# Hybrid attention-recurrent layer with mixture of experts and gated per-layer embedding

A Trainium2 kernel in Tile, and a series of changes to it. Each change is traced through the code, then its result is given.

The kernel runs one layer over 256 tokens: attention heads and a recurrent branch feed an output projection, then a router picks experts for each token, and a gated embedding is added at the end. Most weights stream by DMA from SP into tiles of 8 KiB per partition in `ring`, `ring2` and `ring3`, and the deque `slots` says which pool serves the next tile. In the expert part PE gathers tokens with `sel01`, `copies` cuts out each round's rows on DVE or Activation, `stage1` multiplies them, and `finish` generators, advanced one segment per `step()`, scale the rows and write `store`. Then `down`, `scatter` and the `gate_step` generators produce the output blocks while `slot_split` prepares the last gate weights. SP, PE, DVE and Activation keep the code order under `tc.manual_schedule`, and Tile's slot waits and semaphores order the engines against each other.

## The inputs

The reference program's inputs, by name, type and shape:

~~~text
x: float32 [1, 256, 2048]
p: float32 [1, 1, 256, 256]
mix_norm: float32 [1, 2048]
w_in: float32 [1, 2048, 5128]
b_forget: float32 [1, 8]
q_norm: float32 [1, 128]
k_norm: float32 [1, 128]
conv_w: float32 [1, 4, 1024]
conv_b: float32 [1, 1024]
w_rec_gate: float32 [1, 8, 128, 128]
b_rec_gate: float32 [1, 1024]
w_in_gate: float32 [1, 8, 128, 128]
b_in_gate: float32 [1, 1024]
lru_lambda: float32 [1, 1024]
w_out: float32 [1, 2048, 2048]
ffn_norm: float32 [1, 2048]
w_router_group: float32 [1, 2048, 4]
w_router_expert: float32 [1, 2048, 32]
w_expert_gate: float32 [1, 32, 2048, 256]
w_expert_up: float32 [1, 32, 2048, 256]
w_expert_down: float32 [1, 32, 256, 2048]
ple_norm: float32 [1, 2048]
w_ple_gate: float32 [1, 2048, 2048]
w_ple_up: float32 [1, 256, 2048]
~~~

## The kernel

This version passes the check below. Parts that the changes do not touch are left out, as marked.

~~~python
from collections import deque
from contextlib import ExitStack
import concourse.bass as bass
import concourse.tile as tile
from concourse import bass_utils, mybir
from concourse.bass import ds, ts
from concourse.masks import make_identity
from concourse._compat import with_exitstack
F32 = mybir.dt.float32
F32R = mybir.dt.float32r
BF16 = mybir.dt.bfloat16
I32 = mybir.dt.int32
U32 = mybir.dt.uint32
AF = mybir.ActivationFunctionType
ALU = mybir.AluOpType
AX = mybir.AxisListType
PSUM = bass.MemoryType.PSUM
P = 128
S = 256
D = 2048
KT = D // P
NH = 8
DH = 128
NE = 32
CAP = 64
EPS = 1e-6
RING = 6
RING2 = 4
RING3 = 7
NEG = 1e30
WARM = 12
LIGHT = 32
HEAVY = 4
ROUNDS = tuple((128 * r, 64, (2 * r, 2 * r + 1)) for r in range(HEAVY // 2)) + tuple(
    (64 * HEAVY + 32 * (j - HEAVY), LIGHT, tuple(range(j, j + 4))) for j in range(HEAVY, NE, 4))
SLOTS = 128 * len(ROUNDS)
BLOCKS = ((0, 512), (512, 512), (1024, 512), (1536, 512))
FIXED = 4
STAGE1 = tuple((CAP, (j, j + 1)) for j in range(0, FIXED + HEAVY, 2)) + tuple(
    (LIGHT, tuple(range(j, j + 4))) for j in range(FIXED + HEAVY, NE, 4))
EARLY = (((3, 0),), ((2, 1), (3, 1)))
# ... lines 42 to 55 left out
def hymba_layer_kernel(ctx, tc, x, xT, gains, w_in, w_f, rnn_v, w_gates, qk_g, b_f, w_out,
# ... lines 57 to 59 left out
    const = ctx.enter_context(tc.tile_pool(name="const", bufs=1))
    ring = ctx.enter_context(tc.tile_pool(name="ring", bufs=RING))
    psum1 = ExitStack()
    acc = psum1.enter_context(tc.tile_pool(name="acc", bufs=4, space=PSUM))
    tps = psum1.enter_context(tc.tile_pool(name="tps", bufs=4, space=PSUM))
    slots = deque([ring] * RING)
    def slot():
        pool = slots.popleft()
        slots.append(pool)
        return pool.tile([P, 2048], F32, tag="w", name="wchunk")
    def chunk(src):
        t = slot()[:, :src.shape[1]]
        nc.sync.dma_start(t, src)
        return t
    def bank(pool, tag):
        return pool.tile([P, 512], F32, tag=tag, name=tag)
    gain_sb = const.tile([P, 3, KT], F32, name="gain_sb")
    nc.scalar.dma_start(gain_sb, gains)
    rnnv = const.tile([P, 8, 8], F32, name="rnnv")
    nc.scalar.dma_start(rnnv, rnn_v)
    qkg = const.tile([P, 2], F32, name="qkg")
    nc.scalar.dma_start(qkg, qk_g)
    bf_sb = const.tile([96, 1], F32, name="bf_sb")
    nc.scalar.dma_start(bf_sb, b_f)
    h = const.tile([P, 2, D], F32, name="h")
# ... lines 85 to 87 left out
    prep = ctx.enter_context(tc.tile_pool(name="prep", bufs=4, side="right"))
    rx_pool = phase1.enter_context(tc.tile_pool(name="mixp", bufs=1, side="right"))
    xstack = ExitStack()
    xpool = xstack.enter_context(tc.tile_pool(name="xpool", bufs=1))
    w1 = ExitStack()
    wk = w1.enter_context(tc.tile_pool(name="wk", bufs=1, side="right"))
    xh = [xpool.tile([P, 4, S], F32R, name=f"xh{c}") for c in range(4)]
    xl = [xpool.tile([P, 4, S], F32R, name=f"xl{c}") for c in range(4)]
# ... lines 96 to 111 left out
    def X(kt):
        return xh[kt // 4][:, kt % 4, :], xl[kt // 4][:, kt % 4, :]
    mh = rx_pool.tile([P, KT, S], F32R, name="mh")
    ml = rx_pool.tile([P, KT, S], F32R, name="ml")
    ident = const.tile([P, P], F32, name="ident")
    make_identity(nc, ident)
    ones = const.tile([P, P], F32, name="ones")
    nc.vector.memset(ones, 1.0)
    copied = const.tile([P, 1], F32, name="copied")
# ... lines 121 to 125 left out
    tri = const.tile([P, P], F32, name="tri")
    nc.gpsimd.memset(tri, 0.0)
    nc.gpsimd.affine_select(tri, tri, [[-1, P]], ALU.is_ge, NEG, base=0, channel_multiplier=1)
    mhalf = const.tile([P, 16], F32, name="mhalf")
    nc.gpsimd.memset(mhalf, -0.5)
    wg = wk.tile([P, 2, 8, P], F32, name="wg")
    def rsqrt_mean(dst, src, n, cnt):
        nc.gpsimd.tensor_scalar(dst, src, 1.0 / cnt, EPS, ALU.mult, ALU.add)
        nc.gpsimd.tensor_tensor(dst, dst, mhalf[:, :n], ALU.pow)
    WB = 12
    rstd = const.tile([P, 2], F32, name="rstd")
    rbc = wk.tile([P, S], F32, name="rbc")
    def load_x():
        for tb in range(2):
            nc.sync.dma_start(h[:, tb, :], x[tb * P:(tb + 1) * P, :])
        ss = wk.tile([P, 2], F32, name="ss")
        for tb in range(2):
            junk = wk.tile([P, D], BF16, tag="v", name="junk", bufs=2)
# ... lines 144 to 146 left out
        for tb in range(2):
            dg = wk.tile([P, P], F32, tag="w2", name="dg", bufs=WB)
# ... lines 149 to 151 left out
    def split_unit(raw):
        uh = prep.tile([P, 512], F32R, tag="uh", name="uh")
        ul = prep.tile([P, 512], F32R, tag="ul", name="ul")
        with tc.high_priority():
            nc.scalar.activation(uh, raw, AF.Copy)
            nc.vector.tensor_tensor(ul, raw, uh.bitcast(F32), ALU.subtract)
        return uh, ul
# ... lines 159 to 197 left out
    sp8 = wk.tile([P, 2, 8], F32, name="sp8")
    def rnn_const():
        lam = rnnv[:, 7, :]
        e = wk.tile([P, 8], F32, name="sp_e")
        nc.scalar.activation(e, lam, AF.Abs)
        nc.scalar.activation(e, e, AF.Exp, scale=-1.0)
        l1 = wk.tile([P, 8], F32, name="sp_l")
        log1p_exp_neg(nc, lambda nm: wk.tile([P, 8], F32, name=nm), l1, e)
        m = wk.tile([P, 8], F32, name="sp_m")
        nc.vector.tensor_scalar(m, lam, -1.0, 0.0, ALU.mult, ALU.max)
        nc.vector.tensor_tensor(m, m, l1, ALU.add)
        nc.vector.tensor_scalar(sp8[:, 0, :], m, 8.0, None, ALU.mult)
        nc.vector.tensor_scalar(sp8[:, 1, :], m, -8.0, None, ALU.mult)
    def w2(nm):
        return wk.tile([P, 2, S], F32, tag="w2", name=nm, bufs=WB)
    def rnn_half(n0, px, pg):
        rb = rbc[:, None, :].to_broadcast([P, 2, S])
        zs, ys = [], []
        for j in range(2):
            rxp = wk.tile([P, 2, S + 4], F32, tag="rxp", name="rxp", bufs=2)
# ... lines 218 to 271 left out
    cT = wk.tile([P, 2, NH], F32, name="cT")
    c3 = wk.tile([96, S], BF16, name="c3")
    sel = wk.tile([96, NH, P], BF16, name="sel")
    def forget():
        wfr = wk.tile([P, KT, NH], F32, tag="w2", name="wfr", bufs=WB)
        nc.scalar.dma_start(wfr, w_f)
        wf = wk.tile([P, KT, 2, NH], F32R, tag="w2", name="wf", bufs=WB)
        nc.scalar.activation(wf[:, :, 0, :], wfr, AF.Copy)
        nc.vector.tensor_tensor(wf[:, :, 1, :], wfr, wf[:, :, 0, :].bitcast(F32), ALU.subtract)
        fold8 = wk.tile([16, NH], F32, name="fold8")
        nc.vector.tensor_tensor(fold8, ident[0:16, 0:NH], ident[0:16, NH:16], ALU.add)
        sel8 = wk.tile([96, NH], F32, name="sel8")
# ... lines 284 to 290 left out
        fs = wk.tile([16, S], F32, tag="w2", name="fs", bufs=WB)
        nc.vector.tensor_tensor(fs, ps[0:16, :S], rbc[0:16, :], ALU.mult)
        fw = wk.tile([16, 12, NH], F32, tag="w2", name="fw", bufs=WB)
# ... lines 294 to 297 left out
        z, e, l1, c_sb = [wk.tile([96, S], F32, tag="w2", name=nm, bufs=WB) for nm in ("fz", "fe", "fl", "c_sb")]
# ... lines 299 to 301 left out
        log1p_exp_neg(nc, lambda nm: wk.tile([96, S], F32, tag="w2", name=nm, bufs=WB), l1, e)
# ... lines 303 to 316 left out
    gqk = wk.tile([P, 1], F32, name="gqk")
    def normed(ps, nm):
        ss = wk.tile([P, 2, 4], F32, tag="qss", name="qss", bufs=2)
        for tb in range(2):
            for hh in range(4):
                jk = wk.tile([P, P], BF16, tag="jk", name="jk", bufs=2)
                nc.scalar.activation(jk, ps[tb][:, hh * P:(hh + 1) * P], AF.Square, scale=rstd[:, tb:tb + 1],
                                     accum_out=ss[:, tb, hh:hh + 1])
        sc = wk.tile([P, 2, 4], F32, tag="qsc", name="qsc", bufs=2)
# ... lines 326 to 328 left out
        for hh in range(4):
            o = wk.tile([P, 2, P], F32, tag="qkn", name=nm, bufs=8)
# ... lines 331 to 334 left out
    def evac_v(ps):
        v = wk.tile([P, 2, 512], F32, tag="v", name="v", bufs=2)
        for tb in range(2):
            nc.scalar.activation(v[:, tb, :], ps[tb], AF.Copy, scale=rstd[:, tb:tb + 1])
        return v
    def attention(hd, qn, kn, v):
# ... lines 341 to 346 left out
        qkT = wk.tile([P, 4, P], F32, tag="qkT", name="qkT", bufs=2)
# ... lines 348 to 351 left out
        csm = wk.tile([P, 3, P], F32, tag="csm", name="csm", bufs=2)
# ... lines 353 to 359 left out
        pr = wk.tile([P, 3, P], F32, tag="pr", name="pr", bufs=2)
# ... lines 361 to 363 left out
        mx = wk.tile([P, 6], F32, tag="mx", name="mx", bufs=2)
# ... lines 365 to 374 left out
        pT = wk.tile([P, 3 * P], F32, tag="pT", name="pT", bufs=2)
# ... lines 376 to 415 left out
    def w_out_evac(nh, ps):
        for n in range(2):
            for tb in range(2):
                hs = h[:, tb, (2 * nh + n) * 512:(2 * nh + n + 1) * 512]
                nc.vector.tensor_tensor(hs, hs, ps[2 * tb + n], ALU.add)
    xstack.close()
    const2 = ctx.enter_context(tc.tile_pool(name="const2", bufs=1, reuse_waits="tile"))
    rank_bc = const2.tile([P, 2, NE], F32, name="rank_bc")
    row0 = const2.tile([P, NE], F32, name="row0")
    offi = const2.tile([P, FIXED], I32, name="offi")
    ku = const2.tile([P, NE], F32, name="ku")
    place = const2.tile([P, 3, NE], I32, name="place")
    sorted_id = const2.tile([P, NE], I32, name="sorted_id")
    slot_id = const2.tile([P, len(ROUNDS)], F32, name="slot_id")
    dest = const2.tile([P, 2, 2, 2], F32, name="dest")
    ids = const2.tile([P, NE], I32, name="ids")
    starts = const2.tile([P, NE], I32, name="starts")
    wr = const2.tile([P, 2, 2, 2], F32, name="wr")
    scat8 = const2.tile([P, S], F32R, name="scat8")
    sort_t = tri.rearrange("p (a e) -> p a e", a=4)
    cap_t = rnnv.rearrange("p a b -> p (a b)").rearrange("p (a e) -> p a e", a=2)
    overn = const2.tile([P, 1], I32, name="overn")
    off = const2.tile([P, NE], F32, name="off")
    iota = const2.tile([P, P], F32, name="iota")
    pos01 = const2.tile([P, 2, 2], F32, name="pos01")
    ring2 = ctx.enter_context(tc.tile_pool(name="ring2", bufs=RING2, reuse_waits="tile"))
# ... lines 442 to 448 left out
    ring3 = r3.enter_context(tc.tile_pool(name="ring3", bufs=RING3, reuse_waits="tile"))
    slots.extend([ring3] * RING3)
    rt = phase1.enter_context(tc.tile_pool(name="rt", bufs=1, side="right", reuse_waits="tile"))
    wrt = rt.tile([P, KT, 36], F32, name="wrt")
# ... lines 453 to 456 left out
    grp = rt.tile([P, 4, 8], F32, name="grp")
    nc.gpsimd.iota(grp, [[1, 4], [0, 8]], base=0, channel_multiplier=0, allow_small_or_imprecise_dtypes=True)
    lower = rt.tile([P, P], BF16, name="lower")
    nc.gpsimd.memset(lower, 1.0)
    nc.gpsimd.affine_select(lower, lower, [[1, P]], ALU.is_gt, 0.0, base=0, channel_multiplier=-1)
    ones_bf = rt.tile([P, P], BF16, name="ones_bf")
    nc.gpsimd.memset(ones_bf, 1.0)
    fold = rt.tile([P, 36], F32, name="fold")
    nc.vector.tensor_tensor(fold, ident[:, 0:36], ident[:, 64:100], ALU.add)
    lgs = rt.tile([P, S], F32, name="lgs")
    nc.gpsimd.memset(lgs, 0.0)
    ss2 = rt.tile([P, 2, 4], F32, name="ss2")
    w_out_steps(0, ps0, range(8))
    w_out_evac(0, ps0)
    def router_chunk(n, lg):
        hT = rt.tile([P, 4, S], F32, tag="hT", name="hT", bufs=2)
# ... lines 473 to 489 left out
        for tb in range(2):
            jk = rt.tile([P, 512], BF16, tag="rjk", name="rjk", bufs=2)
            nc.scalar.activation(jk, h[:, tb, n * 512:(n + 1) * 512], AF.Square, accum_out=ss2[:, tb, n:n + 1])
    def w_out_n(n, steps, ps):
        for st in steps:
            w = chunk(w_out[1, 4 * (n - 2) + st])
            for j in range(4):
                k = korder[4 * st + j]
                uh, ul = split_unit(w[:, j * 512:(j + 1) * 512])
                for tb in range(2):
                    c = slice(tb * P, (tb + 1) * P)
                    nc.tensor.matmul(ps[tb], mh[:, k, c], uh, start=st + j == 0, stop=False)
                    nc.tensor.matmul(ps[tb], mh[:, k, c], ul, start=False, stop=False)
                    nc.tensor.matmul(ps[tb], ml[:, k, c], uh, start=False, stop=st == 3 and j == 3)
    def w_out_n_evac(n, ps):
        for tb in range(2):
            hs = h[:, tb, n * 512:(n + 1) * 512]
            nc.vector.tensor_tensor(hs, hs, ps[tb], ALU.add)
# ... lines 508 to 522 left out
    def split_h(n):
        for tb in range(2):
            a = prep.tile([P, 512], F32R, tag="uh", name="hh")
            b = prep.tile([P, 512], F32R, tag="ul", name="hl")
            hs = h[:, tb, n * 512:(n + 1) * 512]
            nc.scalar.activation(a, hs, AF.Copy)
            nc.gpsimd.tensor_tensor(b, hs, a.bitcast(F32), ALU.subtract)
            hsplit.append((a, b))
    rstd2 = const2.tile([P, 2], F32, name="rstd2")
# ... lines 532 to 537 left out
    def keep_warm(src, cnt):
        ps = bank(acc, "acc")
        for _ in range(cnt):
            nc.tensor.matmul(ps[:, :P], ident, src, start=True, stop=True)
# ... lines 542 to 545 left out
    g8 = const2.tile([P, 2, 8], F32, name="g8")
    nc.gpsimd.memset(g8, -NEG)
    e32 = rt.tile([P, 2, NE], F32, name="e32")
    oh = const2.tile([P, 2, 2, NE], F32, name="oh")
    asg = const2.tile([P, 2, NE], BF16, name="asg")
    mg = const2.tile([P, 2, 8], F32, name="mg")
    me = const2.tile([P, 2, 8], F32, name="me")
    ig = rt.tile([P, 2, 8], U32, name="ig")
    ie = rt.tile([P, 2, 8], U32, name="ie")
    fi = const2.tile([P, 1], F32, name="fi")
    gm = const2.tile([P, 2, NE], F32, name="gm")
    gn = const2.tile([P, 2, NE], F32, name="gn")
    wt = const2.tile([P, 2, 8], F32, name="wt")
# ... lines 559 to 580 left out
    pos = rt.tile([P, 2, NE], F32, name="pos")
# ... lines 582 to 589 left out
    pj = rt.tile([P, 2, 2, NE], F32, name="pj")
# ... lines 591 to 593 left out
    skey = const2.tile([P, 3, NE], F32, name="skey")
    rks = const2.tile([P, 2, NE], F32, name="rks")
    cns = const2.tile([P, NE], F32, name="cns")
# ... lines 597 to 614 left out
    def by_rank_rest():
# ... lines 616 to 625 left out
        cmp = srt.tile([P, 2, NE * FIXED], F32, tag="cmp", name="few")
# ... lines 627 to 643 left out
    def token_weights():
        nc.vector.tensor_tensor(wt[:, :, 0:1], me[:, :, 1:2], me[:, :, 0:1], ALU.subtract)
        nc.vector.tensor_tensor(g8[:, :, 0:4], g8[:, :, 0:4], mg[:, :, 0:1].to_broadcast([P, 2, 4]), ALU.subtract)
        for tb in range(2):
            r = rstd2[:, tb:tb + 1]
            nc.scalar.activation(wt[:, tb, 1:2], wt[:, tb, 0:1], AF.Exp, scale=r)
            nc.scalar.activation(g8[:, tb, 4:8], g8[:, tb, 0:4], AF.Exp, scale=r, accum_out=wt[:, tb, 2:3])
        nc.vector.tensor_scalar(gn, asg, -1000.0, 1000.0, ALU.mult, ALU.add)
        nc.vector.tensor_tensor(rank_bc, gn, rks, ALU.add)
    def token_weights_rest():
        nc.vector.scalar_tensor_tensor(wt[:, :, 3:4], wt[:, :, 1:2], 1.0, wt[:, :, 2:3], ALU.add, ALU.mult)
        nc.vector.reciprocal(wt[:, :, 3:4], wt[:, :, 3:4])
        nc.vector.tensor_tensor(wt[:, :, 4:5], wt[:, :, 3:4], wt[:, :, 1:2], ALU.mult)
        for tb in range(2):
            nc.vector.tensor_scalar(gm[:, tb, :], oh[:, tb, 0, :], wt[:, tb, 3:4], None, ALU.mult)
            nc.vector.scalar_tensor_tensor(gm[:, tb, :], oh[:, tb, 1, :], wt[:, tb, 4:5], gm[:, tb, :], ALU.mult, ALU.add)
            for k in range(2):
                nc.vector.tensor_scalar(wr[:, tb, k, 0:1], wt[:, tb, 3 + k:4 + k], rstd2[:, tb:tb + 1], None, ALU.mult)
                nc.vector.tensor_copy(wr[:, tb, k, 1:2], rstd2[:, tb:tb + 1])
    def by_count():
# ... lines 664 to 667 left out
        cmp = srt.tile(wide, BF16, tag="cmp", name="cmp")
        ohd = srt.tile([P, 2, NE], F32, name="ohd")
        ord1, base1, cap1 = skey[:, 1, :], skey[:, 2, :], asg[:, 0, :]
        def dests(n, cap, start):
            nc.vector.tensor_tensor(gn, rks, cap[:, None, :].to_broadcast(two), ALU.is_ge)
            nc.vector.scalar_tensor_tensor(gn, gn, 4000.0, rks, ALU.mult, ALU.add)
            nc.vector.tensor_tensor(gn, gn, start[:, None, :].to_broadcast(two), ALU.add)
            for tb in range(2):
                nc.vector.tensor_tensor(ohd, oh[:, tb, :, :], gn[:, tb:tb + 1, :].to_broadcast(two), ALU.mult)
                nc.vector.tensor_reduce(dest[:, n, tb, :], ohd, AX.X, ALU.add)
# ... lines 678 to 705 left out
        cmp = srt.tile(wide, BF16, tag="cmp", name="cmp")
# ... lines 707 to 712 left out
        over = srt.tile(wide, BF16, tag="cmp", name="over")[:, 0:4, :]
# ... lines 714 to 717 left out
    def scatter_map():
        slots.remove(ring3)
        held = ring3.tile([P, 8, S], F32R, tag="w", name="held")
# ... lines 721 to 723 left out
        for k in range(2):
            for tb in range(2):
                dg = mw.tile([P, P], F32, tag="q", name="dg")
                nc.vector.tensor_scalar(dg, ident, dest[:, 1, tb, k:k + 1], None, ALU.mult)
                nc.tensor.matmul(pt[:, (2 * k + tb) * P:(2 * k + tb + 1) * P], ones, dg, start=True, stop=True)
        rows = srt.tile([P, 2, S], F32, tag="cmp", name="rows")
# ... lines 730 to 737 left out
    dram = ctx.enter_context(tc.tile_pool(name="dram", bufs=1, space=bass.MemoryType.DRAM))
    h1 = dram.tile([P, 2, D], F32, name="h1")
# ... lines 740 to 743 left out
    mw = moe.enter_context(tc.tile_pool(name="mw", bufs=2, side="right", reuse_waits="tile"))
    gath = ExitStack()
    xsp = gath.enter_context(tc.tile_pool(name="xsp", bufs=1, side="right", reuse_waits="tile"))
    ahead, gates, gate_pools = {}, [], []
    xsT = [xsp.tile([P, 2, 512], F32, name=f"xsT{g}") for g in range(2)]
    with ExitStack() as early:
        for i, keys in enumerate(EARLY):
            pool = early.enter_context(tc.tile_pool(name=f"early{i}", bufs=len(keys), side="right", reuse_waits="tile"))
            for key in keys:
                ahead[key] = pool.tile([P, 2048], F32, tag="w", name="wchunk")
# ... lines 754 to 757 left out
        for src in (w_pu[0], w_pu[1], w_pg[0][0], w_pg[0][1]):
            gates.append(chunk(src))
            gate_pools.append(slots.pop())
        for e, q in sum(EARLY, ()):
            nc.sync.dma_start(ahead[e, q], w_gu[e, q])
    g = 2
    for i, keys in enumerate(EARLY):
        pool = gath.enter_context(tc.tile_pool(name=f"xsp{i}", bufs=1, side="right", reuse_waits="tile"))
        xsT += [pool.tile([P, 2, 512], F32, name=f"xsT{g + k}") for k in range(2 * len(keys))]
        g += 2 * len(keys)
    srt = gath.enter_context(tc.tile_pool(name="srt", bufs=1, side="right", reuse_waits="tile"))
    p_s1, p_y, p_o, p_t = [moe.enter_context(tc.tile_pool(name=n, bufs=2, space=PSUM, reuse_waits="tile"))
# ... lines 770 to 772 left out
    sel01 = [xsp.tile([P, 512], F32R, name=f"sel01{tb}") for tb in range(2)]
    def select(half):
        if half:
            nc.vector.tensor_scalar(pos01, pos01, -float(S), None, ALU.add)
        for tb in range(2):
            sl = sel01[tb][:, half * S:(half + 1) * S]
            nc.vector.tensor_scalar(sl, iota256, pos01[:, tb, 0:1], None, ALU.is_equal)
            nc.vector.scalar_tensor_tensor(sl, iota256, pos01[:, tb, 1:2], sl.bitcast(F32), ALU.is_equal, ALU.add)
    select(0)
    def split_for(i):
        if i % 2 == 1 and i < 13:
            split_h((i + 3) // 2 % 4)
    def gather(i):
        half, g = divmod(i, 8)
        ps = bank(p_t, "t") if g % 2 == 0 else bank(p_o, "o")
        cols = slice(half * S, (half + 1) * S)
        for j in range(2):
            c = slice(((2 * g + j) % 4) * P, ((2 * g + j) % 4 + 1) * P)
            for tb in range(2):
                a, b = hsplit[2 * (i // 2) + tb]
                nc.tensor.matmul(ps[:, j * S:(j + 1) * S], a[:, c], sel01[tb][:, cols], start=tb == 0, stop=False)
                nc.tensor.matmul(ps[:, j * S:(j + 1) * S], b[:, c], sel01[tb][:, cols], start=False, stop=tb == 1)
        return ps
    def evacuate(i, ps):
        half, g = divmod(i, 8)
        cols = slice(half * S, (half + 1) * S)
        for j in range(2):
            gn_ = gain_sb[:, 1, 2 * g + j:2 * g + j + 1]
            if j == 0:
                nc.scalar.activation(xsT[g][:, j, cols], ps[:, j * S:(j + 1) * S], AF.Copy, scale=gn_)
            else:
                nc.vector.tensor_scalar(xsT[g][:, j, cols], ps[:, j * S:(j + 1) * S], gn_, None, ALU.mult)
    def engine_of(r):
        return nc.scalar if r in (1, 3) else nc.vector
    def offsets(r):
        width, who = STAGE1[r]
        eng = engine_of(r)
        if r < FIXED // 2:
            return [eng.value_load(offi[0:1, u:u + 1], min_val=0, max_val=CAP * (FIXED - 1)) for u in who]
        return [eng.value_load(starts[0:1, u:u + 1], min_val=0, max_val=512 - width) for u in who]
    def copies(r, g, offs):
        width = STAGE1[r][0]
        xs = xsp.tile([P, 2, P], F32, tag="xs", name="xs", bufs=4)
        for i, o in enumerate(offs):
            to, src = xs[:, :, i * width:(i + 1) * width], xsT[g][:, :, ds(o, width)]
            if engine_of(r) is nc.scalar:
                nc.scalar.activation(to, src, AF.Copy)
            else:
                nc.vector.tensor_copy(to, src)
        return xs
    def stage1(r, g, xs, ws, s1):
        width = STAGE1[r][0]
        for j in range(2):
            kt = 2 * g + j
            for i, w in enumerate(ws):
                k = (kt % 4) * 512
                nc.tensor.matmul(s1[i * width:(i + 1) * width, :], xs[:, j, i * width:(i + 1) * width], w[:, k:k + 512],
                                 start=kt == 0, stop=kt == KT - 1)
    def slot_masks(r):
        masks = []
        for tb in range(2):
            q = mw.tile([P, 2, P], F32, tag="q", name="q")
            d = mw.tile([P, 2], F32, tag="d", name="d")
            nc.gpsimd.tensor_scalar(d, dest[:, 0, tb, :], float(-P * r), None, ALU.add)
            for k in range(2):
                nc.gpsimd.tensor_scalar(q[:, k, :], iota, d[:, k:k + 1], None, ALU.is_equal)
            masks.append(q)
        return masks
    def slot_scalars(masks):
        pt = bank(p_t, "t")
        for tb, q in enumerate(masks):
            for k in range(2):
                nc.tensor.matmul(pt[:, 0:2], q[:, k, :], wr[:, tb, k, :], start=tb + k == 0, stop=tb + k == 2)
        sc = mw.tile([P, 2], F32, tag="sc", name="sc")
        nc.vector.tensor_copy(sc, pt[:, 0:2])
        return sc
    store, scat = [], []
    def hold(p):
        if p == 0:
            for f in range(2):
                slots.remove(ring3)
                store.append(ring3.tile([P, 2048], F32, tag="w", name="store")[:, :SLOTS + LIGHT])
    def finish(r, masks):
        width, who = STAGE1[r]
        s1 = banks.pop(r)
        sc = slot_scalars(masks)
        sg = mw.tile([P, 256], F32, tag="sg", name="sg", bufs=1)
        nc.scalar.activation(sg, s1[:, 0:256], AF.Silu, scale=sc[:, 1:2])
        yield
        hid = mw.tile([P, 256], F32, tag="hid", name="hid")
        nc.vector.scalar_tensor_tensor(hid, s1[:, 256:512], sc[:, 0:1], sg, ALU.mult, ALU.mult)
        pt = bank(p_t, "t")
        for f in range(2):
            nc.tensor.transpose(pt[:, f * P:(f + 1) * P], hid[:, f * P:(f + 1) * P], ident)
        yield
        for i, u in enumerate(who):
            at = [nc.scalar.value_load(place[0:1, k, u:u + 1], min_val=0, max_val=m)
                  for k, m in enumerate((LIGHT, SLOTS - LIGHT, SLOTS)) if width == CAP or k == 1]
            for f in range(2):
                part = pt[:, f * P + i * width:f * P + (i + 1) * width]
                if width == CAP:
                    nc.scalar.activation(store[f][:, ds(at[1], LIGHT)], part[:, ds(at[0], LIGHT)], AF.Copy)
                    nc.scalar.activation(store[f][:, ds(at[2], LIGHT)], part[:, LIGHT:], AF.Copy)
                else:
                    nc.scalar.activation(store[f][:, ds(at[0], LIGHT)], part, AF.Copy)
            yield
    def down(r, b):
        c0, cn = BLOCKS[b]
        first, width, who = ROUNDS[r]
        per = 1024 // cn
        y = bank(p_y, "y")
        ws = []
        for i, j in enumerate(who):
            if i % per == 0:
                both = slot()[:, :2 * cn * min(per, len(who))].rearrange("p (i f) -> p i f", f=2 * cn)
            ex = nc.sync.value_load(sorted_id[0:1, j:j + 1], min_val=0, max_val=NE - 1)
            nc.sync.dma_start(both[:, i % per, :], w_dn[b][ds(ex, 1)].rearrange("a p f -> p (a f)"))
            ws.append(both[:, i % per, :].rearrange("p (k f) -> p k f", k=2))
        for f in range(2):
            for i, w in enumerate(ws):
                nc.tensor.matmul(y[i * width:(i + 1) * width, :cn], store[f][:, first + i * width:first + (i + 1) * width],
                                 w[:, f, :], start=f == 0, stop=f == 1)
        yh = plb.tile([P, 512], F32R, tag="yh", name="yh")[:, :cn]
        yl = plb.tile([P, 512], F32R, tag="yl", name="yl")[:, :cn]
        nc.scalar.activation(yh, y[:, :cn], AF.Copy)
        nc.vector.tensor_tensor(yl, y[:, :cn], yh.bitcast(F32), ALU.subtract)
        return r, yh, yl
    def scatter(o, p, *parts):
        for i, yy in enumerate(parts):
            for tb in range(2):
                nc.tensor.matmul(o[tb][:, :yy.shape[1]], scat[p][:, tb * P:(tb + 1) * P], yy, start=p + i == 0, stop=p + i == len(ROUNDS))
    u, held_up = [], [None, None]
    def ple_in():
        held_up[0] = srt.tile([P, 2 * S], F32, tag="cmp", name="pTs")
        nc.sync.dma_start(held_up[0], pT.rearrange("p a b -> p (a b)"))
    def ple_up(n):
        if n == 0:
            u.extend(ring2.tile([P, 2048], F32, tag="w", name="u") for _ in range(2))
            for _ in range(2):
                slots.remove(ring2)
        held_up[1] = gates[n // 2]
        if n % 2 == 0:
            slots.append(gate_pools[n // 2])
        ph, pl = [t.rearrange("p (a b) -> p a b", a=2) for t in split_unit(held_up[0])]
        units = [split_unit(held_up[1][:, (2 * (n % 2) + k) * 512:(2 * (n % 2) + k + 1) * 512]) for k in range(2)]
        for tb in range(2):
            ps = bank(p_o, "o")
            cs = slice(tb * P, (tb + 1) * P)
            for k in range(2):
                uh, ul = units[k]
                nc.tensor.matmul(ps, ph[:, k, cs], uh, start=k == 0, stop=False)
                nc.tensor.matmul(ps, ph[:, k, cs], ul, start=False, stop=False)
                nc.tensor.matmul(ps, pl[:, k, cs], uh, start=False, stop=k == 1)
            nc.scalar.activation(u[tb][:, n * 512:(n + 1) * 512], ps, AF.Copy)
    def s1_bank(r):
        return bank(p_y, "y") if r in (2, 3) else bank(p_s1, "s1")
    order.close()
    order.enter_context(tc.manual_schedule(engines={
        mybir.EngineType.SP, mybir.EngineType.PE, mybir.EngineType.DVE, mybir.EngineType.Activation}))
    pairs = FIXED // 2
    last = len(STAGE1) - 1
    banks, offs, who, ws, todo = {}, {}, {}, {}, deque()
    def experts(r):
        return [nc.sync.value_load(ids[0:1, u:u + 1], min_val=0, max_val=NE - 1) for u in STAGE1[r][1]]
    def fetch(r, q):
        if r < pairs:
            return [ahead[e, q] for e in STAGE1[r][1]]
        if q == 0:
            who[r] = experts(r)
        got = []
        for e in who[r]:
            got.append(slot())
            nc.sync.dma_start(got[-1], w_gu[ds(e, 1), q].rearrange("a p f -> p (a f)"))
        return got
    def step():
        while todo and next(todo[0], todo) is todo:
            todo.popleft()
    hold(0)
    counts = by_count()
    for r in range(pairs):
        offs[r] = offsets(r)
        banks[r] = s1_bank(r)
    evacuate(0, gather(0))
    xs = [copies(r, 0, offs[r]) for r in range(pairs)]
    for i in range(16):
        g = i % 8
        first = pairs * (i // 8)
        if i == 8:
            for r in range(pairs, 2 * pairs):
                banks[r] = s1_bank(r)
        now = xs
        if i < 15:
            evacuate(i + 1, gather(i + 1))
            ahead_of = pairs * ((i + 1) // 8)
            xs = [copies(r, (i + 1) % 8, offs[r]) for r in range(ahead_of, ahead_of + pairs)]
            split_for(i + 1)
        for r in range(first, first + pairs):
            if g % 2 == 0:
                ws[r] = fetch(r, g // 2)
# ... lines 972 to 976 left out
        elif i == 2:
            token_weights()
            select(1)
        elif i == 3:
            token_weights_rest()
        elif i < 8:
            next(counts, None)
        if i == 6:
            for r in range(pairs, 2 * pairs):
                offs[r] = offsets(r)
        if i == 7:
            todo.append(finish(0, slot_masks(0)))
        if i == 11:
            todo.append(finish(1, slot_masks(1)))
        if i in (14, 15):
            next(counts, None)
        if i >= 8:
            step()
    offs[2 * pairs] = offsets(2 * pairs)
    parts = scatter_map()
    for r in range(2 * pairs, last + 1):
        banks[r] = s1_bank(r)
        if r > 2 * pairs:
            todo.append(finish(r - 1, masks))
        masks = None
        for g in range(8):
            if g % 2 == 0:
                ws[r] = fetch(r, g // 2)
            xs = copies(r, g, offs[r])
            stage1(r, g, xs, ws[r], banks[r])
            if r == 2 * pairs and g in (0, 4):
                todo.append(finish(r - 2 + g // 4, slot_masks(r - 2 + g // 4)))
            step()
            if r > 2 * pairs and g >= 3:
                next(parts, None)
            if r == last - 2 and g == 0:
                ple_in()
            if r == last - 1 and g % 2 == 0:
                ple_up(g // 2)
            if r < last and g == 6:
                offs[r + 1] = offsets(r + 1)
            if masks is None and g == {2 * pairs: 7, 2 * pairs + 1: 4}.get(r, 1):
                masks = slot_masks(r)
    for _ in parts:
        pass
    todo.append(finish(last, masks))
    step()
    gath.close()
    plb = moe.enter_context(tc.tile_pool(name="plb", bufs=2, side="right", reuse_waits="tile"))
    z = plb.tile([P, 2, D], F32, name="z", bufs=1)
    ss3 = plb.tile([P, 2, len(BLOCKS)], F32, name="ss3", bufs=1)
    rstd3 = plb.tile([P, 2], F32, name="rstd3", bufs=1)
    end = len(BLOCKS) - 1
    def gate_block(b):
        c0, cn = BLOCKS[b]
        th = plb.tile([P, 4, S], F32R, tag="th", name="th")
        tl = plb.tile([P, 4, S], F32R, tag="tl", name="tl")
        for a in range(0, 4, 2):
            ps = bank(p_y, "y") if b == end else bank(p_t, "t")
            for j in range(2):
                kt = c0 // P + a + j
                for tb in range(2):
                    nc.tensor.transpose(ps[:, j * S + tb * P:j * S + (tb + 1) * P], h[:, tb, kt * P:(kt + 1) * P], ident)
            for j in range(2):
                kt = c0 // P + a + j
                g = gain_sb[:, 2, kt:kt + 1]
                nc.scalar.activation(th[:, a + j, :], ps[:, j * S:(j + 1) * S], AF.Copy, scale=g)
                nc.vector.scalar_tensor_tensor(tl[:, a + j, :], ps[:, j * S:(j + 1) * S], g,
                                               th[:, a + j, :].bitcast(F32), ALU.mult, ALU.subtract)
        for tb in range(2):
            jk = plb.tile([P, 512], BF16, tag="jk", name="jk", bufs=1)
            nc.scalar.activation(jk[:, :cn], h[:, tb, c0:c0 + cn], AF.Square, accum_out=ss3[:, tb, b:b + 1])
        if b == end:
            nc.vector.tensor_reduce(rstd3, ss3, AX.X, ALU.add)
            rsqrt_mean(rstd3, rstd3, 2, D)
        return th, tl
    def gate_chunk(b, n):
        if b == 0 and n < 2:
            slots.append(gate_pools[2 + n])
            return gates[2 + n]
        return chunk(w_pg[b][n])
    def units_of(w, js):
        return [split_unit(w[:, j * 512:(j + 1) * 512]) for j in js]
    def gate_mm(ps, t, tb, j, unit, start, stop, cols=slice(0, 512)):
        th, tl = t
        cs = slice(tb * P, (tb + 1) * P)
        o, a, c = ps[:, :cols.stop - cols.start], unit[0][:, cols], unit[1][:, cols]
        nc.tensor.matmul(o, th[:, j, cs], a, start=start, stop=False)
        nc.tensor.matmul(o, th[:, j, cs], c, start=False, stop=False)
        nc.tensor.matmul(o, tl[:, j, cs], a, start=False, stop=stop)
    def gate_step(b, n, t, units, w, mid=None):
        pool, tag = (p_s1, "s1") if n % 2 == 0 else (p_t, "t")
        ps = [bank(pool, tag) for _ in range(2)]
        for a in range(2):
            for j in range(2 * a, 2 * a + 2):
                for tb in range(2):
                    gate_mm(ps[tb], t, tb, j, units[j], j == 0, j == 3)
            if a == 0:
                units += units_of(w, range(2, 4))
                if mid is not None:
                    mid()
        yield
        for tb in range(2):
            zz = z[:, tb, n * 512:(n + 1) * 512]
            if b == 0:
                nc.scalar.activation(zz, ps[tb], AF.Copy)
            else:
                nc.vector.tensor_tensor(zz, zz, ps[tb], ALU.add)
        yield
    def slot_split(w):
        pair = []
        for _ in range(2):
            lent.append(slots.popleft())
            pair.append(lent[-1].tile([P, 4, 512], F32R, tag="w", name="half"))
        for j in range(4):
            raw, uh, ul = w[:, j * 512:(j + 1) * 512], pair[0][:, j, :], pair[1][:, j, :]
            nc.scalar.activation(uh, raw, AF.Copy)
            nc.vector.tensor_tensor(ul, raw, uh.bitcast(F32), ALU.subtract)
            if j % 2:
                yield [(pair[0][:, k, :], pair[1][:, k, :]) for k in range(j + 1)]
    def all_of(gen):
        for got in gen:
            pass
        return got
    def add_rows(o, b):
        c0, cn = BLOCKS[b]
        for tb in range(2):
            hs = h[:, tb, c0:c0 + cn]
            nc.vector.tensor_tensor(hs, hs, o[tb][:, :cn], ALU.add)
    warm = plb.tile([P, 2], F32, name="warm", bufs=1)
    t, split, lent = None, {}, []
    ready = down(0, 0)
    for b in range(end + 1):
        o = [bank(p_o, "o") for _ in range(2)]
        for r in range(1, len(ROUNDS)):
            n = r // 2 - 1 if b > 0 and r % 2 == 0 else None
            if n is not None:
                w = gate_chunk(b - 1, n)
                units = units_of(w, range(2))
            nxt = down(r, b)
            scatter(o, *ready)
            ready = nxt
            if n is not None and not (b == end and n == 3):
                for _ in gate_step(b - 1, n, t, units, w):
                    pass
            if b == 0 and todo:
                step()
            if b == end and r in (5, 7):
                split[r // 2 - 2] = all_of(slot_split(gate_chunk(end, r // 2 - 2)))
            if b == end and r == 3:
                nc.scalar.activation(warm, rstd2, AF.Sigmoid)
        if b < end:
            scatter(o, *ready)
            add_rows(o, b)
            ready = down(0, b + 1)
            t = gate_block(b)
    def last_rows():
        scatter(o, *ready)
        add_rows(o, end)
    left = gate_step(end - 1, 3, t, units, w, last_rows)
    next(left)
    late = [gate_chunk(end, n) for n in range(2, 4)]
    t = gate_block(end)
    next(left)
    def post(n, tb, ps, c0, cn):
        cs = slice(n * 512 + c0, n * 512 + c0 + cn)
        zz = z[:, tb, cs]
        nc.vector.tensor_tensor(zz, zz, ps[:, :cn], ALU.add)
        nc.scalar.activation(zz, zz, AF.Sigmoid, scale=rstd3[:, tb:tb + 1])
        yield
        nc.vector.tensor_tensor(zz, zz, u[tb][:, cs], ALU.mult)
        nc.vector.tensor_tensor(zz, zz, h[:, tb, cs], ALU.add)
        nc.sync.dma_start(out[tb * P:(tb + 1) * P, cs], zz)
    coming = None
    for n in range(4):
        pool, tag = ((p_s1, "s1"), (p_t, "t"), (p_y, "y"), (p_o, "o"))[n]
        if n < 2:
            coming = slot_split(late[n])
        for tb in range(2):
            for c0, cn in (((0, 512),) if (n, tb) != (3, 1) else ((0, 256), (256, 256))):
                ps = bank(pool, tag) if c0 == 0 else bank(p_s1, "s1")
                for j in range(4):
                    gate_mm(ps, t, tb, j, split[n][j], j == 0, j == 3, slice(c0, c0 + cn))
                if n < 2:
                    split[n + 2] = next(coming)
                done = post(n, tb, ps, c0, cn)
                next(done)
                for _ in done:
                    pass
        for _ in range(2):
            slots.append(lent.pop(0))
    moe.close()
    r3.close()
    while ring3 in slots:
        slots.remove(ring3)
    def overflow():
        st = ExitStack()
        p_s1, p_y, p_o, p_t = [st.enter_context(tc.tile_pool(name=n, bufs=2, space=PSUM, reuse_waits="tile"))
                               for n in ("q_s1", "q_y", "q_o", "q_t")]
        mw = st.enter_context(tc.tile_pool(name="ov", bufs=2, side="right", reuse_waits="tile"))
        hd1 = mw.tile([P, 2, D], F32, name="hd1", bufs=1)
        nc.sync.dma_start(hd1, h1)
        vals = mw.tile([P, 2, 128], F32, tag="ow", name="vals")
# ... lines 1180 to 1184 left out
        inc = mw.tile([P, 4, 128], F32, tag="q", name="inc")
# ... lines 1186 to 1189 left out
        lst = mw.tile([P, 2, 16], F32, tag="lst", name="lst", bufs=1)
        lsti = mw.tile([P, 2, 16], I32, tag="lsti", name="lsti", bufs=1)
# ... lines 1192 to 1198 left out
        with tc.For_i(0, nov, 1) as i:
# ... lines 1200 to 1203 left out
            rc = mw.tile([P, 8], F32, tag="orc", name="orc", bufs=1)
# ... lines 1205 to 1209 left out
            q = mw.tile([P, 2, CAP], F32, tag="q", name="oq")
            for tb in range(2):
                nc.vector.tensor_scalar(q[:, tb, :], iota[:, :CAP], rc[:, 2 + tb:3 + tb], None, ALU.is_equal)
            xs = mw.tile([P, KT, CAP], F32, tag="oxs", name="oxs", bufs=1)
            for kt in range(KT):
                pt = bank(p_t, "t")
                for tb in range(2):
                    nc.tensor.matmul(pt[:, :CAP], hd1[:, tb, kt * P:(kt + 1) * P], q[:, tb, :], start=tb == 0, stop=tb == 1)
                nc.vector.tensor_scalar(xs[:, kt, :], pt[:, :CAP], gain_sb[:, 1, kt:kt + 1], None, ALU.mult)
            pt = bank(p_t, "t")
            for tb in range(2):
                nc.tensor.matmul(pt[:CAP, 0:2], q[:, tb, :], rc[:, 4 + 2 * tb:6 + 2 * tb], start=tb == 0, stop=tb == 1)
            sc = mw.tile([P, 3], F32, tag="sc", name="osc")
# ... lines 1223 to 1227 left out
            sT = mw.tile([P, S], F32R, tag="sT", name="osT")
            nc.scalar.activation(sT[:CAP, :], pt[:CAP, :S], AF.Copy)
            s1 = bank(p_s1, "s1")
            for c in range(8):
                w = mw.tile([P, 2, 512], F32, tag="ow", name="ow")
# ... lines 1233 to 1237 left out
            sg = mw.tile([P, 256], F32, tag="sg", name="osg")
            nc.scalar.activation(sg[:CAP, :], s1[:CAP, 0:256], AF.Silu, scale=sc[:CAP, 1:2])
            hid = mw.tile([P, 256], F32, tag="hid", name="ohid")
# ... lines 1241 to 1244 left out
            hidT = mw.tile([P, 2, CAP], F32, tag="hidT", name="ohidT")
            nc.vector.tensor_copy(hidT.rearrange("p a b -> p (a b)"), pt[:, :2 * CAP])
            for b, (c0, cn) in enumerate(BLOCKS):
                w = mw.tile([P, 2, 512], F32, tag="ow", name="owd")[:, :, :cn]
# ... lines 1249 to 1252 left out
                yh = mw.tile([P, 512], F32R, tag="yh", name="oyh")[:, :cn]
                yl = mw.tile([P, 512], F32R, tag="yl", name="oyl")[:, :cn]
# ... lines 1255 to 1264 left out
    def ple_phase():
        st = ExitStack()
        ple = st.enter_context(tc.tile_pool(name="ple", bufs=1, side="right", reuse_waits="tile"))
        p_a = st.enter_context(tc.tile_pool(name="p_a", bufs=4, space=PSUM, reuse_waits="tile"))
        p_b = st.enter_context(tc.tile_pool(name="p_b", bufs=4, space=PSUM, reuse_waits="tile"))
        ss3 = ple.tile([P, 2, 4], F32, name="ss3")
        th = ple.tile([P, KT, S], F32R, name="th")
        tl = ple.tile([P, KT, S], F32R, name="tl")
# ... lines 1273 to 1285 left out
        for n in range(4):
            for tb in range(2):
                jk = ple.tile([P, 512], BF16, tag="pjk", name="pjk", bufs=1)
                nc.scalar.activation(jk, h[:, tb, n * 512:(n + 1) * 512], AF.Square, accum_out=ss3[:, tb, n:n + 1])
        rstd3 = ple.tile([P, 2], F32, name="rstd3")
        nc.vector.tensor_reduce(rstd3, ss3, AX.X, ALU.add)
        rsqrt_mean(rstd3, rstd3, 2, D)
        for n in range(4):
# ... lines 1294 to 1305 left out
            for tb in range(2):
                cs = slice(n * 512, (n + 1) * 512)
                sg = ple.tile([P, 512], F32, tag="psg", name="psg", bufs=2)
# ... lines 1309 to 1318 left out
def lay_out(i):
# ... lines 1320 to 1343 left out
    return {
# ... lines 1345 to 1352 left out
        "b_f": c(np.tile(i["b_forget"][0], 12)[:, None]),
# ... lines 1354 to 1361 left out
def kernel(**inputs):
# ... lines 1363 to 1367 left out
    args = [
        nc.dram_tensor(k, a.shape, mybir.dt.from_np(a.dtype), kind="ExternalInput").ap()
        for k, a in arrays.items()
    ]
    args.append(nc.dram_tensor("out", (S, D), F32, kind="ExternalOutput").ap())
# ... lines 1373 to 1377 left out
~~~

## The check

Each version is built for the chip and then run in the instruction-level simulator with its race detector on. The run must end, and the outputs must be finite and agree with the reference within bounds. A version can fail by a data race (a PSUM bank conflict among them), a semaphore race, a deadlock, NaN or inf, wrong values, a read of memory that it has not written, or a refusal by the build. The simulator fills memory that was never written with NaN and refuses most reads of bytes that still belong to an earlier tile. Tile gives a tile its slot at its first write; tiles of one tag take their slots in the order in which the code first writes them, while other ready work may be reordered; a deadlock over slots is found when the kernel is built.

## Change 1, to the kernel above

~~~diff
--- before.py
+++ after.py
@@ -812,7 +812,7 @@
         return [eng.value_load(starts[0:1, u:u + 1], min_val=0, max_val=512 - width) for u in who]
     def copies(r, g, offs):
         width = STAGE1[r][0]
-        xs = xsp.tile([P, 2, P], F32, tag="xs", name="xs", bufs=4)
+        xs = xsp.tile([P, 2, P], F32, tag="xs", name="xs", bufs=3)
         for i, o in enumerate(offs):
             to, src = xs[:, :, i * width:(i + 1) * width], xsT[g][:, :, ds(o, width)]
             if engine_of(r) is nc.scalar:
@@ -856,7 +856,7 @@
         width, who = STAGE1[r]
         s1 = banks.pop(r)
         sc = slot_scalars(masks)
-        sg = mw.tile([P, 256], F32, tag="sg", name="sg", bufs=1)
+        sg = mw.tile([P, 256], F32, tag="sg", name="sg")
         nc.scalar.activation(sg, s1[:, 0:256], AF.Silu, scale=sc[:, 1:2])
         yield
         hid = mw.tile([P, 256], F32, tag="hid", name="hid")
@@ -1092,12 +1092,7 @@
             raw, uh, ul = w[:, j * 512:(j + 1) * 512], pair[0][:, j, :], pair[1][:, j, :]
             nc.scalar.activation(uh, raw, AF.Copy)
             nc.vector.tensor_tensor(ul, raw, uh.bitcast(F32), ALU.subtract)
-            if j % 2:
-                yield [(pair[0][:, k, :], pair[1][:, k, :]) for k in range(j + 1)]
-    def all_of(gen):
-        for got in gen:
-            pass
-        return got
+        return [(pair[0][:, k, :], pair[1][:, k, :]) for k in range(4)]
     def add_rows(o, b):
         c0, cn = BLOCKS[b]
         for tb in range(2):
@@ -1122,7 +1117,7 @@
             if b == 0 and todo:
                 step()
             if b == end and r in (5, 7):
-                split[r // 2 - 2] = all_of(slot_split(gate_chunk(end, r // 2 - 2)))
+                split[r // 2 - 2] = slot_split(gate_chunk(end, r // 2 - 2))
             if b == end and r == 3:
                 nc.scalar.activation(warm, rstd2, AF.Sigmoid)
         if b < end:
@@ -1137,6 +1132,8 @@
     next(left)
     late = [gate_chunk(end, n) for n in range(2, 4)]
     t = gate_block(end)
+    for n in range(2, 4):
+        split[n] = slot_split(late[n - 2])
     next(left)
     def post(n, tb, ps, c0, cn):
         cs = slice(n * 512 + c0, n * 512 + c0 + cn)
@@ -1147,24 +1144,22 @@
         nc.vector.tensor_tensor(zz, zz, u[tb][:, cs], ALU.mult)
         nc.vector.tensor_tensor(zz, zz, h[:, tb, cs], ALU.add)
         nc.sync.dma_start(out[tb * P:(tb + 1) * P, cs], zz)
-    coming = None
+    behind = iter(())
     for n in range(4):
         pool, tag = ((p_s1, "s1"), (p_t, "t"), (p_y, "y"), (p_o, "o"))[n]
-        if n < 2:
-            coming = slot_split(late[n])
         for tb in range(2):
             for c0, cn in (((0, 512),) if (n, tb) != (3, 1) else ((0, 256), (256, 256))):
                 ps = bank(pool, tag) if c0 == 0 else bank(p_s1, "s1")
                 for j in range(4):
                     gate_mm(ps, t, tb, j, split[n][j], j == 0, j == 3, slice(c0, c0 + cn))
-                if n < 2:
-                    split[n + 2] = next(coming)
                 done = post(n, tb, ps, c0, cn)
                 next(done)
-                for _ in done:
+                for _ in behind:
                     pass
-        for _ in range(2):
-            slots.append(lent.pop(0))
+                behind = done
+    for _ in behind:
+        pass
+    slots.extend(lent)
     moe.close()
     r3.close()
     while ring3 in slots:
~~~

The change cuts xs to three buffers, gives sg two, makes slot_split an ordinary function that splits both late chunks before the output loop, delays each second half of post, and returns lent pools at the end. Two things are to be checked: whether copies can always obtain an xs slot without a circular wait, and whether slots supplies every half tile a ring slot that earlier work releases.

`now = xs` keeps the two tiles of step i for its `stage1` matmuls, while `copies` first writes two more for step i + 1. The copy for the lower round runs on DVE and takes the third slot, which is unused at step 0 and which step i - 1 released after that. The other copy runs on Activation, as `engine_of` says for rounds 1 and 3, and waits for `now[0]`. The PE matmuls that release it need tiles issued earlier and weights from `ahead` or from DMAs on SP, and nothing that stands behind the waiting copy on Activation. From round 4 on, each `copies` is followed at once by its `stage1`.

`ring` and `ring3` alone give `slots` 6 + 7 entries. Four go to gates and come back, two go to `store` and one to `held`, so ten stay. The first two `slot_split` calls take four. At least six are left when the two `late` chunks rotate to the back, so the four new halves pop the entries in front. Those last served `down` weights, which matmuls already issued read, or gate chunks already split, the newest inside the first `next(left)`. Each half waits on earlier work only.

Verdict: it passes the check.

Result: the version passed the check.

## Change 2, to the kernel above

This one passes the check and is taken as given; a later change starts from it.

~~~diff
--- before.py
+++ after.py
@@ -1086,8 +1086,9 @@
     def slot_split(w):
         pair = []
         for _ in range(2):
-            lent.append(slots.popleft())
-            pair.append(lent[-1].tile([P, 4, 512], F32R, tag="w", name="half"))
+            pool = slots.popleft()
+            slots.append(pool)
+            pair.append(pool.tile([P, 4, 512], F32R, tag="w", name="half"))
         for j in range(4):
             raw, uh, ul = w[:, j * 512:(j + 1) * 512], pair[0][:, j, :], pair[1][:, j, :]
             nc.scalar.activation(uh, raw, AF.Copy)
@@ -1104,7 +1105,7 @@
             hs = h[:, tb, c0:c0 + cn]
             nc.vector.tensor_tensor(hs, hs, o[tb][:, :cn], ALU.add)
     warm = plb.tile([P, 2], F32, name="warm", bufs=1)
-    t, split, lent = None, {}, []
+    t, split = None, {}
     ready = down(0, 0)
     for b in range(end + 1):
         o = [bank(p_o, "o") for _ in range(2)]
@@ -1163,8 +1164,6 @@
                 next(done)
                 for _ in done:
                     pass
-        for _ in range(2):
-            slots.append(lent.pop(0))
     moe.close()
     r3.close()
     while ring3 in slots:
~~~

## Change 3, on top of change 2

~~~diff
--- before.py
+++ after.py
@@ -1015,7 +1015,7 @@
                 ple_up(g // 2)
             if r < last and g == 6:
                 offs[r + 1] = offsets(r + 1)
-            if masks is None and g == {2 * pairs: 7, 2 * pairs + 1: 4}.get(r, 1):
+            if masks is None and g == (7 if r == 2 * pairs else 1):
                 masks = slot_masks(r)
     for _ in parts:
         pass
~~~

The change moves the slot_masks call for round 2 * pairs + 1 from g equal to 4 to g equal to 1. Two things are to be checked: whether slot_scalars of the previous round has been issued before the new masks need its q and d slots, and whether the dg tiles of scatter_map, which share tag q, can get slots while those masks await their own slot_scalars.

`finish(2, ...)` and `finish(3, ...)` are appended at g 0 and 4 of round 4, and each has four yields. `step()` at g 0 of round 5 therefore ends `finish(3)` and starts `finish(4)`, whose `slot_scalars` matmuls release both q tiles. The d tiles are read only by the gpsimd compares. At g 1 the masks of round 5 get both q and both d slots.

Tag "q" of `mw` has `bufs=2`, and round 5's masks now fill it. PE reads them only in `slot_scalars` of `finish(5)`, which is appended when round 6 begins. At g 3 of round 5 the first `next(parts, None)` enters `scatter_map`, which writes `dg`, also of tag "q". Zero of two slots are free, so `dg` waits for `slot_scalars` of round 5. PE keeps code order and has the matmul of `ones` with `dg` ahead of it, and that matmul waits for `dg`. The circle is closed: PE stops, the later `stage1` matmuls release no weight slots, and the masks of later rounds wait as well.

Verdict: it deadlocks.

Result: the version deadlocked.

~~~text
DeadlockException: Deadlock detected!
Tile d_6040 (needed by I-6041, InstTensorScalarPtr from kernel.py::836) is waiting for a slot of tag 'd' (without tag= or offset=, a tile's tag is its name) of pool 'mw' (bufs=2); all of that tag's slots are held by d_5751, d_5756.
Tile dg_5517 (needed by I-5518, InstTensorScalarPtr from kernel.py::727) is waiting for a slot of tag 'q' of pool 'mw' (bufs=2); all of that tag's slots are held by q_5449, q_5454.
Tile wchunk_5706 (needed by I-5707, InstDMACopy from kernel.py::945) is waiting for a slot of tag 'w' of pool 'ring2' (bufs=4); all of that tag's slots are held by wchunk_5531, wchunk_5533, wchunk_5535, wchunk_5704.
If the tiles on a line above must be live at the same time, raise bufs= for their tag or give some of them another tag.
  line 1372, in kernel: with tile.TileContext(nc) as tc:
~~~

## Change 4, on top of change 1

~~~diff
--- before.py
+++ after.py
@@ -812,7 +812,7 @@
         return [eng.value_load(starts[0:1, u:u + 1], min_val=0, max_val=512 - width) for u in who]
     def copies(r, g, offs):
         width = STAGE1[r][0]
-        xs = xsp.tile([P, 2, P], F32, tag="xs", name="xs", bufs=3)
+        xs = xsp.tile([P, 2, P], F32, tag="xs", name="xs", bufs=4)
         for i, o in enumerate(offs):
             to, src = xs[:, :, i * width:(i + 1) * width], xsT[g][:, :, ds(o, width)]
             if engine_of(r) is nc.scalar:
@@ -856,7 +856,7 @@
         width, who = STAGE1[r]
         s1 = banks.pop(r)
         sc = slot_scalars(masks)
-        sg = mw.tile([P, 256], F32, tag="sg", name="sg")
+        sg = mw.tile([P, 256], F32, tag="sg", name="sg", bufs=1)
         nc.scalar.activation(sg, s1[:, 0:256], AF.Silu, scale=sc[:, 1:2])
         yield
         hid = mw.tile([P, 256], F32, tag="hid", name="hid")
~~~

The change returns xs to four buffers in xsp and sg to one buffer in mw, leaving the output loop and slot_split as they are. Two things are to be checked: whether the single sg is read for hid before the next finish needs its slot, and whether xsp with four xs buffers fits beside the other pools open on the right side.

`nc.scalar.activation(sg, s1[:, 0:256], AF.Silu, scale=sc[:, 1:2])` writes `sg` in the first segment of `finish`, and the `hid` line on DVE reads it in the second. `step()` advances only `todo[0]` and goes on to the next generator after that one has ended. When a later `finish` writes `sg`, the DVE read of the earlier one already stands in front of it in the code, and it needs only `s1`, `sc`, the old `sg` and one of two `hid` slots, which transposes issued earlier release. Activation may wait for that read, but DVE waits for nothing behind the new write.

An xs slot is 2 x 128 x 4 = 1024 bytes per partition, and an sg slot is 256 x 4 = 1024. `xsp` grows by exactly what `mw` loses, so the sum is unchanged while `xsp` is open, first beside the early pools and then beside `xsp0`, `xsp1` and `srt`. After `gath.close()` the 16 KiB of `xsp` and 24 KiB of `xsp0` and `xsp1`, plus at least 2304 bytes of `srt`, are free: 43264 bytes. The tiles of `plb` come to 42032, beside a smaller `mw`.

Verdict: it passes the check.

Result: the version passed the check.

## Change 5, on top of change 4

~~~diff
--- before.py
+++ after.py
@@ -982,10 +982,12 @@
         elif i < 8:
             next(counts, None)
         if i == 6:
+            select(1)
             for r in range(pairs, 2 * pairs):
                 offs[r] = offsets(r)
+            masks = slot_masks(0)
         if i == 7:
-            todo.append(finish(0, slot_masks(0)))
+            todo.append(finish(0, masks))
         if i == 11:
             todo.append(finish(1, slot_masks(1)))
         if i in (14, 15):
@@ -998,7 +1000,6 @@
         banks[r] = s1_bank(r)
         if r > 2 * pairs:
             todo.append(finish(r - 1, masks))
-        masks = None
         for g in range(8):
             if g % 2 == 0:
                 ws[r] = fetch(r, g // 2)
~~~

The change adds a select(1) call and a slot_masks(0) call at i equal to 6, passes those masks to finish(0), and removes the masks = None line from the later round loop. Two things are to be checked: whether pos01 is reduced by S exactly once before gather reads the second half of sel01, and whether each later finish receives masks built for its own round.

`elif i == 2:` still calls `select(1)`, and `if i == 6:` now calls it again. Each call adds `-float(S)` to `pos01`, so it is lowered by 512 before `gather(8)`, issued at i 7, reads the second half of `sel01`. Those columns then match positions from 512 on instead of 256 to 511. That is a fault of values, which only a built kernel could show; the masks stop the build first.

From i 6 on, `masks` names the two q tiles of round 0. Without `masks = None` the test `masks is None` never holds, so `finish(4)` to `finish(9)` all receive round 0's masks. These tiles keep both slots of tag "q" in `mw` until `slot_scalars` of round 9 has read them. At i 11 `slot_masks(1)` needs two q slots, and zero are free. `slot_scalars` of `finish(1)` waits on PE for those new masks. The matmuls of `finish(4)` to `finish(9)`, which would release the old ones, stand behind it in code order. Neither side can move, which is a deadlock.

Verdict: it deadlocks.

Result: the version deadlocked.

~~~text
DeadlockException: Deadlock detected!
Tile q_4713 (needed by I-4716, InstTensorScalarPtr from kernel.py::838) is waiting for a slot of tag 'q' (without tag= or offset=, a tile's tag is its name) of pool 'mw' (bufs=2); all of that tag's slots are held by q_4452, q_4457.
Tile d_5037 (needed by I-5038, InstTensorScalarPtr from kernel.py::836) is waiting for a slot of tag 'd' (without tag= or offset=, a tile's tag is its name) of pool 'mw' (bufs=2); all of that tag's slots are held by d_4714, d_4719.
Tile wchunk_5021 (needed by I-5022, InstDMACopy from kernel.py::945) is waiting for a slot of tag 'w' of pool 'ring2' (bufs=4); all of that tag's slots are held by wchunk_4771, wchunk_4773, wchunk_5017, wchunk_5019.
If the tiles on a line above must be live at the same time, raise bufs= for their tag or give some of them another tag.
[cut]
~~~

## Change 6, to the kernel above

~~~diff
--- before.py
+++ after.py
@@ -812,7 +812,7 @@
         return [eng.value_load(starts[0:1, u:u + 1], min_val=0, max_val=512 - width) for u in who]
     def copies(r, g, offs):
         width = STAGE1[r][0]
-        xs = xsp.tile([P, 2, P], F32, tag="xs", name="xs", bufs=4)
+        xs = xsp.tile([P, 2, P], F32, tag="xs", name="xs", bufs=3)
         for i, o in enumerate(offs):
             to, src = xs[:, :, i * width:(i + 1) * width], xsT[g][:, :, ds(o, width)]
             if engine_of(r) is nc.scalar:
@@ -856,7 +856,7 @@
         width, who = STAGE1[r]
         s1 = banks.pop(r)
         sc = slot_scalars(masks)
-        sg = mw.tile([P, 256], F32, tag="sg", name="sg", bufs=1)
+        sg = mw.tile([P, 256], F32, tag="sg", name="sg")
         nc.scalar.activation(sg, s1[:, 0:256], AF.Silu, scale=sc[:, 1:2])
         yield
         hid = mw.tile([P, 256], F32, tag="hid", name="hid")
~~~

The change lowers the xs buffers in copies from four to three and lets sg in finish use the two buffers that mw gives by default. Two things are to be checked: whether copies for the next step can wait for an xs slot without holding up the stage1 matmuls that release it, and whether mw with a second sg buffer still fits beside xsp, srt and later plb.

At step i, `now = xs` holds two tiles and `copies` asks for two more before `stage1` has read the first pair. The lower round copies on DVE into the third slot, which is unused at step 0 and which the `stage1` matmuls of step i - 1 freed after that. Round 1 or 3 copies on Activation and waits for `now[0]`. Its readers on PE come after `gather(i + 1)`, whose evacuation stands ahead of the copies. They use `ahead` tiles or weights that SP fetches, and nothing that Activation issues after the waiting copy. PE therefore proceeds and frees the slot. From round 4 on, only one xs is written before its `stage1`.

An xs slot and an sg slot are 1024 bytes per partition each, so `mw` plus `xsp` keep their sum beside `srt`. `gath.close()` frees 15360 bytes of `xsp`, 24576 of `xsp0` and `xsp1`, and at least 2304 of `srt`, where `rows` alone makes `cmp` 2048 and `ohd` adds 256: 42240. In `plb`, `z` takes 16384, `th` and `tl` 16384, `yh` and `yl` 8192, `jk` 1024, and three small tiles under 100. That total fits the freed space beside the larger `mw`.

Verdict: it passes the check.

Result: the version passed the check.
